# A change to a kernel

A Trainium2 kernel in raw Bass. Each change is traced through the code before it is run; then its result is given, and at the end why.

## The inputs

From the reference program:

~~~python
D_MODEL = 2048
BATCH = 1
SEQ = 256
DEPTH = 1
N_META = 16
CHUNK = 128
Q_BLOCK = 128
RET_HEADS = 8
RET_QK_DIM = 128
RET_V_DIM = 128
MLA_HEADS = 8
MLA_NOPE = 128
MLA_ROPE = 64
MLA_V = 128
MLA_Q_RANK = 512
MLA_KV_RANK = 256
D_MIX = RET_HEADS * RET_V_DIM + MLA_HEADS * MLA_V
IN_SIZES = (RET_HEADS * RET_QK_DIM, RET_HEADS * RET_QK_DIM, RET_HEADS * RET_V_DIM,
            RET_HEADS * RET_V_DIM, MLA_Q_RANK, MLA_KV_RANK, MLA_ROPE)
D_IN = sum(IN_SIZES)
D_FF = 5632
ROPE_THETA = 10000.0
EPS = 1e-6
kernel_name = "hymba_retnet_mla_macaron_sandwich"
_drawn_inputs = setup_inputs
def setup_inputs(seed: int = 0) -> dict:
    key = jax.random.key(seed)
    ks = jax.random.split(key, 24)
    L = DEPTH
    return {
        "x": jax.random.normal(ks[0], (BATCH, SEQ, D_MODEL), jnp.float32),
        "meta_tokens": jax.random.normal(ks[1], (N_META, D_MODEL), jnp.float32),
        "ffn1_pre_norm": _gain(ks[2], (L, D_MODEL)),
        "ffn1_w_gate": _normal(ks[3], (L, D_MODEL, D_FF), D_MODEL),
        "ffn1_w_up": _normal(ks[4], (L, D_MODEL, D_FF), D_MODEL),
        "ffn1_w_down": _normal(ks[5], (L, D_FF, D_MODEL), D_FF),
        "ffn1_post_norm": _gain(ks[6], (L, D_MODEL)),
        "mix_pre_norm": _gain(ks[7], (L, D_MODEL)),
        "w_in": _normal(ks[8], (L, D_MODEL, D_IN), D_MODEL),
        "ret_group_norm": _gain(ks[9], (L, RET_HEADS * RET_V_DIM)),
        "mla_q_norm": _gain(ks[10], (L, MLA_Q_RANK)),
        "mla_w_uq": _normal(ks[11], (L, MLA_Q_RANK, MLA_HEADS * (MLA_NOPE + MLA_ROPE)), MLA_Q_RANK),
        "mla_kv_norm": _gain(ks[12], (L, MLA_KV_RANK)),
        "mla_w_uk": _normal(ks[13], (L, MLA_KV_RANK, MLA_HEADS * MLA_NOPE), MLA_KV_RANK),
        "mla_w_uv": _normal(ks[14], (L, MLA_KV_RANK, MLA_HEADS * MLA_V), MLA_KV_RANK),
        "w_out": _normal(ks[15], (L, D_MIX, D_MODEL), D_MIX),
        "mix_post_norm": _gain(ks[16], (L, D_MODEL)),
        "ffn2_pre_norm": _gain(ks[17], (L, D_MODEL)),
        "ffn2_w_gate": _normal(ks[18], (L, D_MODEL, D_FF), D_MODEL),
        "ffn2_w_up": _normal(ks[19], (L, D_MODEL, D_FF), D_MODEL),
        "ffn2_w_down": _normal(ks[20], (L, D_FF, D_MODEL), D_FF),
        "ffn2_post_norm": _gain(ks[21], (L, D_MODEL)),
    }
def setup_inputs(seed=0):
    import zlib
    import numpy as np
    out = dict(_drawn_inputs(seed))
    spreads = {}
    factors = {'ffn1_pre_norm': 2.695,
     'ffn1_post_norm': 3.858,
     'ret_group_norm': 33.688,
     'mla_q_norm': 8.0,
     'mla_kv_norm': 8.0,
     'mix_post_norm': 11.242,
     'ffn2_pre_norm': 18.984,
     'ffn2_post_norm': 33.92}
    for name, (base, spread) in spreads.items():
        noise = np.random.default_rng([zlib.crc32(name.encode()), seed]).standard_normal(out[name].shape)
        drawn = base * np.exp(spread * noise) if base else spread * noise
        out[name] = __import__('jax').numpy.asarray(drawn.astype(out[name].dtype))
    for name, factor in factors.items():
        out[name] = (out[name] * factor).astype(out[name].dtype)
    return out
~~~

## The kernel

This version passes the check below. Parts that the changes do not touch are left out, as marked.

~~~python
from contextlib import ExitStack
import numpy as np
import concourse.bass as bass
from concourse import mybir
ACT = mybir.ActivationFunctionType
ALU = mybir.AluOpType
AX = mybir.AxisListType
F32 = mybir.dt.float32
F32R = mybir.dt.float32r
P = 128
DM, FF = 2048, 5632
REAL, META = 256, 16
# ... lines 13 to 19 left out
PAIRS = HEADS // 2
# ... lines 21 to 23 left out
SEGS = FF // SEG
FFN_UNITS = 12 * SEGS
PRE_UNITS = 7
PAIR_UNITS = 11
OUT_UNITS = 4
U_FFN = (0, FFN_UNITS + PRE_UNITS + PAIRS * (PAIR_UNITS + OUT_UNITS))
# ... lines 30 to 35 left out
A_MIX = 4 + 4 * SEGS
# ... lines 37 to 44 left out
def pair_unit(p, j):
    if isinstance(p, int):
        return U_MIX + (j if p == 0 else PAIR_UNITS + 15 * (p - 1) + j)
# ... lines 48 to 73 left out
def build(nc, a, out):
    ctx = ExitStack()
    with ctx:
# ... lines 77 to 141 left out
        bank = [ctx.enter_context(nc.psum_tensor(f"bank{i}", [P, 512], F32)) for i in range(8)]
# ... lines 143 to 174 left out
        acc_ready = sem("acc_ready")
# ... lines 176 to 192 left out
        mix_hi_done = sem("mix_hi_done")
# ... lines 194 to 199 left out
        probsT_ready = sem("probsT_ready")
        mla_out = sem("mla_out")
# ... lines 202 to 244 left out
        def _(sp):
            def load(u, u0, halves):
                if not (isinstance(u, int) and u < SLOTS):
# ... lines 248 to 283 left out
            def pair_loads(u, u0, c256, c384, p2):
# ... lines 285 to 296 left out
                if not isinstance(p2, int):
# ... lines 298 to 324 left out
            with sp.Fori(0, PAIRS - 1) as i:
                u0 = U_MIX + PAIR_UNITS
# ... lines 327 to 400 left out
        def _(act_e):
            def copy(o, i):
                return nc.scalar.activation(o, i, ACT.Copy)
            def split(u, u0, kind="full", filled=0):
                act_e.wait_ge(raw_full[u0 % SLOTS], filled + FILL * (u0 // SLOTS + 1))
                if not (isinstance(u, int) and u < SLOTS):
# ... lines 407 to 424 left out
            def square_output(stage, q, n):
                for i in range(4):
                    c = 4 * q + i
                    if q < 3 or i == 3:
                        act_e.wait_ge(acc_ready, A_DONE[stage] + q + 1)
# ... lines 430 to 486 left out
                last = None
                for b in range(P // width):
                    o = b ^ 1
                    last = copy(swap[b * width:(b + 1) * width, 0:n], src[o * width:(o + 1) * width, 0:n])
                last.then_inc(swapped, 1)
            def pair_projections(j, u, r0, h0, first):
                if j in (1, 3, 8, 9):
                    act_e.wait_ge(unit_used, u + j + 1)
                if j == 1:
                    for c in range(2):
                        swap_halves(r0 + c, bank[c], TOK, 64)
                if j == 3:
                    for c in range(2):
                        swap_halves(r0 + 2 + c, bank[2 + c], REAL, 64)
                if j == 7:
                    for c in range(2):
                        act_e.wait_ge(rg_scaled, h0 + c + 1)
                        nc.scalar.activation(ret_gate[:, c, :], ret_gate[:, c, :], ACT.Silu).then_inc(gate_ready, 1)
                if j == 8:
                    for c in range(2):
                        copy(mla_q[:, c, :], bank[c][:, 0:REAL]).then_inc(mq_ready, 1)
                    swap_halves(r0 + 4, bank[2], REAL, 32)
                if j == 9:
                    for c in range(2):
                        copy(mla_k[:, c, :], bank[(3, 0)[c]][:, 0:TOK]).then_inc(mk_ready, 1)
                    for c in range(2):
                        act_e.wait_ge(v_tr, h0 + c + 1)
                        b = bank[(5, 7)[c]]
                        copy(ret_v[:, c, 0:REAL], b[:, 0:REAL])
                        copy(ret_v[0:META, c, REAL:], b[0:META, REAL:3 * P]).then_inc(v_ready, 1)
            def attention(j, h0, m0):
                if j == 1:
                    for c in range(2):
                        act_e.wait_ge(ret_out, h0 + c + 1)
                        copy(ret_o[:, c, :], bank[4 + 2 * c][:, 0:REAL])
                        nc.scalar.activation(ret_sq[:, c, :], bank[4 + 2 * c][:, 0:REAL], ACT.Square).then_inc(ret_sq_done, 1)
                if j == 2:
                    exps(h0)
# ... lines 525 to 541 stand in the diff
                    act_e.wait_ge(neg_max, hd * 2 + (t + 1))
                    nc.scalar.activation(probs[:, t, :], probs[:, t, :], ACT.Exp, bias=small[:, 4 + t:5 + t],
                                         accum_out=small[:, 6 + t:7 + t]).then_inc(exp_done, 1)
            def probs_copy(hd):
                act_e.wait_ge(probs_tr, hd + 1)
                copy(sc[:, 0, 0:3 * P], bank[5][:, 0:3 * P])
                copy(sc[0:META, 0, 3 * P:640], bank[7][0:META, 0:REAL]).then_inc(probsT_ready, 1)
            def mix_hi_ret(h0, m0, c):
                act_e.wait_ge(ret_f, h0 + c + 1)
                copy(dn_hi[:, c, 0:REAL], ret_o[:, c, :]).then_inc(mix_hi_done, 1)
            def mix_hi_mla(hd, c):
                act_e.wait_ge(mla_out, hd + 1)
                copy(dn_hi[:, 2 + c, 0:REAL], bank[4 + 2 * c][:, 0:REAL]).then_inc(mix_hi_done, 1)
            act_e.dma_start(ident[:, :], a["ident"]).then_inc(consts_in, 16)
            for name, at0, rows in (("ffn1_pre_norm", G_PRE[0], KC), ("ffn1_post_norm", G_POST[0], KC),
                                    ("mix_pre_norm", G_PRE[1], KC), ("mix_post_norm", G_POST[1], KC),
                                    ("ffn2_pre_norm", G_PRE[2], KC), ("ffn2_post_norm", G_POST[2], KC),
                                    ("ret_group_norm", G_RET, HEADS), ("mla_q_norm", G_Q, QC),
                                    ("mla_kv_norm", G_KV, CC)):
                act_e.dma_start(gain_rows[at0:at0 + rows, :], a[name].rearrange("o (c p) -> (o c) p", p=P)
                                ).then_inc(consts_in if at0 == 0 else gains_in, 16)
            act_e.dma_start(rope_ret[:, :, :], a["rope_ret"].rearrange("t p n -> p t n")).then_inc(tables_in, 16)
            act_e.dma_start(rope_mla[:, :, :], a["rope_mla"].rearrange("t p n -> p t n")).then_inc(tables_in, 16)
            act_e.dma_start(mask[:, :, :], a["mask"].rearrange("t p n -> p t n")).then_inc(tables_in, 16)
            for c in range(KC):
                if c in UNIT_AT_CHUNK:
                    split(UNIT_AT_CHUNK.index(c), UNIT_AT_CHUNK.index(c))
                if c == 0:
                    act_e.wait_ge(gains_ready, 1)
                operand_hi(0, c, TOK)
            split(3, 3)
            act_e.wait_ge(x_tr, KC)
            act_e.wait_ge(ones_set, 2)
            for c in range(KC):
                square_residual(c, TOK)
            def tail1(u):
                split(u + 2, u + 2, kind="kr" if u + 2 == U_PRE + 2 else "full")
            ffn(0, TOK, tail1)
            std(1, TOK)
            residual_operand(1, TOK)
            def latent_square(before, tiles, n, f):
                for c in range(tiles):
                    act_e.wait_ge(lat_read, before + c + 1)
                    nc.scalar.activation(lat_sq[:, c, 0:n], f[:, c, 0:n], ACT.Square).then_inc(lat_sqd, 1)
            def latent_std(index, rank, n):
                act_e.wait_ge(lat_ms, index + 1)
                nc.scalar.activation(rstd[:, 0:n], bank[7][:, 0:n], ACT.Sqrt, bias=eps, scale=1.0 / rank).then_inc(lat_std, 1)
            def latent_hi(before, tiles, n, f, dst):
                for c in range(tiles):
                    act_e.wait_ge(lat_normed, before + c + 1)
                    copy(dst[:, c, 0:n], f[:, c, 0:n]).then_inc(lat_hi_done, 1)
            for j in range(1, PRE_UNITS):
                u = U_PRE + j
                split(u + 2, u + 2)
                if j == 2:
                    act_e.wait_ge(unit_used, u + 1)
                    swap_halves(0, bank[2], TOK, 32)
                if j == 5:
                    std(2, TOK)
                    latent_square(0, CC, TOK, ckv_f)
            act_e.wait_ge(spilled, 16)
            for j in range(PAIR_UNITS):
                u = U_MIX + j
                split(u + 2, u + 2, kind=pair_kind(j + 2))
                if j == 1:
                    latent_std(0, KV_RANK, TOK)
                    latent_square(CC, QC, REAL, cq_f)
                    latent_hi(0, CC, TOK, ckv_f, ckv_hi)
                if j == 3:
                    latent_std(1, Q_RANK, REAL)
                    latent_hi(CC, QC, REAL, cq_f, cq_hi)
                pair_projections(j, U_MIX, 1, 0, True)
            with act_e.Fori(0, PAIRS - 1) as i:
                u0 = U_MIX + PAIR_UNITS
                u = act_e.snap(i * 15 + u0)
                h0 = act_e.snap(i * 2)
                h1 = act_e.snap(i * 2 + 2)
# ... lines 619 to 629 stand in the diff
            residual_operand(2, REAL)
            last = U_ALL - 1
            def tail2(u):
                if u + 2 <= last:
                    split(u + 2, u + 2)
            ffn(1, REAL, tail2)
            std(5, REAL)
            for b in range(4):
                for t in range(2):
                    act_e.wait_ge(out_tr, 2 * b + t + 1)
                    copy(raw[:, t, b * 512:(b + 1) * 512], bank[4 * t + b][:, :]).then_inc(out_ready, 1)
        @block.tensor
        def _(pe):
            mm = nc.tensor.matmul
            def mm3(o, w, wl, x, xl, first, last):
                mm(o, w, x, start=first, stop=False)
                mm(o, w, xl, start=False, stop=False)
                return mm(o, wl, x, start=False, stop=last)
            def first_unit(u, u0, kh, banks, n, fine, after=None):
                pe.wait_ge(lo_ready, u + 1)
                wh, wl = slot(w_hi, u0, k=8), slot(w_lo, u0, k=8)
                last = None
                for k in range(8):
                    kk = 8 * kh + k
                    pe.wait_ge(hn_ready, fine + kk + 1)
                    for c in range(2):
                        cs = slice(c * P, (c + 1) * P)
                        last = mm3(bank[banks[c]][:, 0:n], wh[:, k, cs], wl[:, k, cs],
                                   hn_hi[:, kk, 0:n], hn_lo[:, kk, 0:n], kk == 0, kk == KC - 1)
                    if k == 7:
                        last.then_inc(unit_used, 1)
                    if after is not None:
                        after(kk)
            def proj_unit(u, u0, kh, banks, n):
                pe.wait_ge(lo_ready, u + 1)
                wh, wl = slot(w_hi, u0, k=8), slot(w_lo, u0, k=8)
                last = None
                for c in range(2):
                    for k in range(8):
                        kk = 8 * kh + k
                        cs = slice(c * P, (c + 1) * P)
                        last = mm3(bank[banks[c]][:, 0:n], wh[:, k, cs], wl[:, k, cs],
                                   hn_hi[:, kk, 0:n], hn_lo[:, kk, 0:n], kk == 0, kk == KC - 1)
                last.then_inc(unit_used, 1)
            def down_unit(u, u0, q, n, tiles=False, second=None):
# ... lines 675 to 684 stand in the diff
                                   k == 0, k == 3)
                    if tiles and i < 3:
                        last.then_inc(tile_done, 1)
                last.then_inc(unit_used, 1)
            def feature_sum(norm, n):
                pe.wait_ge(ssq_ready, norm + 1)
                last = mm(bank[7][:, 0:n], ones[:, :], ssq[:, 0:n], start=True, stop=norm % 2 == 0)
                if norm % 2:
                    for i in range(4):
                        pe.wait_ge(squared, KC * norm + 12 + i + 1)
                        last = mm(bank[7][:, 0:n], ones[:, :], tmp[:, i, 0:n], start=False, stop=i == 3)
                last.then_inc(ms_done, 1)
            def ffn(f, n, after=None):
                U = U_FFN[f]
                ch = 44 * f
                A = A_FFN[f] + 4
                for j in range(8):
                    banks = ((0, 1), (2, 3), (4, 5), (6, 7))[j // 2]
                    if j < 2:
                        first_unit(U + j, U + j, j, banks, n, 2 * KC * f, after if f == 0 else None)
                        continue
                    if j == 2 and f == 0:
                        pe.wait_ge(gains_in, 16 * 8)
                        pe.wait_ge(h_ready, KC)
                        nc.tensor.transpose(bank[7][:, 0:GAINS], gain_rows, ident[0:GAINS, 0:GAINS]).then_inc(gains_tr, 1)
                    if j == 5:
                        if f == 0:
                            pe.wait_ge(gains_ready, 2)
                        feature_sum(4 * f, n)
                    if j == 6:
                        pe.wait_ge(std_done, 4 * f + 1)
                    proj_unit(U + j, U + j, j % 2, banks, n)
                with pe.Fori(0, SEGS - 1) as i:
                    u0 = U + 8
                    u = pe.snap(i * 12 + u0)
                    c0 = pe.snap(i * 4 + (ch + 4))
                    a0 = pe.snap(i * 4 + A)
                    for j in range(4):
                        if j == 0:
                            pe.wait_ge(gate_scaled, c0 - 2)
                            pe.wait_ge(acc_ready, a0)
# ... lines 726 to 728 left out
                    for q in range(4):
# ... lines 730 to 734 left out
                            pe.wait_ge(gate_scaled, c0 + 2)
                            pe.wait_ge(act_done, c0 + 2)
                        if q > 1:
                            pe.wait_ge(acc_ready, a0 + (q - 1))
                        down_unit(u + (4 + q), u0 + 4 + q, q, n,
                                  second=None if q else (act_ready, c0))
                    for j in range(4):
                        if j == 0:
                            pe.wait_ge(acc_ready, a0 + 3)
                        proj_unit(u + (8 + j), u0 + 8 + j, j % 2, ((4, 5), (6, 7))[j // 2], n)
                a0 = A + 4 * (SEGS - 1)
                pe.wait_ge(act_ready, ch + 42)
                pe.wait_ge(gate_scaled, ch + 44)
                pe.wait_ge(act_done, ch + 44)
                for q in range(4):
                    pe.wait_ge(acc_ready, a0 + max(q - 1, 0))
                    u = U + FFN_UNITS - 4 + q
                    down_unit(u, u, q, n, tiles=q == 3, second=None if q else (act_ready, ch + 44))
            def pair_projections(j, u, u0, r0, h0, p0):
                if j < 8:
                    b = ((0, 1), (2, 3))[(j // 2) % 2]
                    n = (TOK, REAL, TOK, REAL)[j // 2]
                    if j == 4:
                        pe.wait_ge(rotated, r0 + 2)
                    if j == 6:
                        pe.wait_ge(rotated, r0 + 4)
                    proj_unit(u + j, u0 + j, j % 2, b, n)
                if j == 8:
                    pe.wait_ge(lo_ready, u + 9)
                    pe.wait_ge(vT_ready, h0 + 2)
                    pe.wait_ge(lat_ready, CC + QC)
                    wh, wl = (slot(r, u0 + 8, k=QC, n=QC * 384) for r in (w_hi, w_lo))
                    last = None
                    for c in range(3):
                        if c == 2:
                            pe.wait_ge(rg_scaled, h0 + 2)
                        for k in range(QC):
                            cs = slice(c * P, (c + 1) * P)
# ... lines 773 to 778 stand in the diff
                            m = META if r == 2 else P
                            last = nc.tensor.transpose(b[0:m, r * P:(r + 1) * P], ret_vT[:, c, r * P:r * P + m], ident[:, :])
                        last.then_inc(v_tr, 1)
                if j == 9:
                    pe.wait_ge(lo_ready, u + 10)
                    wh, wl = (slot(r, u0 + 9, k=CC, n=CC * 256) for r in (w_hi, w_lo))
                    last = None
                    for c in range(2):
                        if c == 1:
                            pe.wait_ge(mq_ready, h0 + 1)
                        for k in range(CC):
                            cs = slice(c * P, (c + 1) * P)
                            last = mm3(bank[(3, 0)[c]][:, 0:TOK], wh[:, k, cs], wl[:, k, cs],
                                       ckv_hi[:, k, 0:TOK], ckv_lo[:, k, 0:TOK], k == 0, k == CC - 1)
                    last.then_inc(unit_used, 1)
                if j == 10:
                    pe.wait_ge(lo_ready, u + 11)
                    wh, wl = (slot(r, u0 + 10, k=CC, n=CC * 256) for r in (w_hi, w_lo))
                    last = None
                    for r in range(3):
                        if r == 0:
                            pe.wait_ge(mq_ready, h0 + 2)
                        if r == 1:
                            pe.wait_ge(rotated, r0 + 5)
                        if r == 2:
                            pe.wait_ge(mk_ready, h0 + 1)
                        o = bank[1 + r][:, 0:REAL]
                        ts = slice(r * P, (r + 1) * P)
                        for k in range(CC):
                            last = mm3(o, ckv_hi[:, k, ts], ckv_lo[:, k, ts], wh[:, k, :], wl[:, k, :],
                                       k == 0, k == CC - 1)
                    last.then_inc(unit_used, 1)
            def values(o, v_real, v_meta, s):
                mm(o[:, 0:REAL], v_real[0], s[:, 0:REAL], start=True, stop=False)
                mm(o[:, P:REAL], v_real[1], s[:, REAL:3 * P], start=False, stop=False)
                return mm(o[:, 0:REAL], v_meta, s[0:META, 3 * P:640], start=False, stop=True)
            def attention(g, h0, r0, p1):
                if g == 0:
                    pe.wait_ge(rotated, r0 + 4)
                    pe.wait_ge(v_ready, h0 + 2)
                    for c in range(2):
                        s, m = bank[4 + 2 * c], bank[5 + 2 * c]
                        k, q = ret_k[:, c, :], ret_q[:, c, :]
                        mm(s[:, 0:REAL], k[:, 0:P], q, start=True, stop=True)
                        mm(s[:, REAL:3 * P], k[:, P:REAL], q[:, P:REAL], start=False, stop=True, skip_group_check=True)
                        mm(m[0:META, 0:REAL], k[:, REAL:TOK], q, start=True, stop=True).then_inc(ret_scores, 1)
                if g == 1:
                    for c in range(2):
                        pe.wait_ge(ret_masked, h0 + c + 1)
                        v = ret_v[:, c, :]
                        values(bank[4 + 2 * c], (v[:, 0:P], v[:, P:REAL]), v[0:META, REAL:3 * P],
                               sc[:, c, :]).then_inc(ret_out, 1)
                if g == 2:
                    for c in range(2):
                        pe.wait_ge(ret_sq_done, h0 + c + 1)
                        mm(bank[4 + 2 * c][:, 0:REAL], ones[:, :], ret_sq[:, c, :], start=True, stop=True).then_inc(ret_ms, 1)
                    mla_s(h0, 0, r0, p1)
                if g == 3:
                    mla_t(h0)
                if g == 4:
                    mla_o(h0, 0)
                    mla_s(h0, 1, r0, p1)
                if g == 5:
                    mla_t(h0 + 1)
                if g == 6:
                    mla_o(h0, 1)
# ... lines 845 to 861 left out
            def mla_o(h0, c):
                pe.wait_ge(probsT_ready, h0 + c + 1)
# ... lines 864 to 876 left out
                for t in range(2):
                    nc.tensor.transpose(b[:, t * P:(t + 1) * P], x_sb[:, t, cs], ident[:, :])
                nc.tensor.transpose(b[:, REAL:TOK], meta_sb[:, cs], ident[0:META, 0:META]).then_inc(x_tr, 1)
            for c in range(X_AHEAD):
                transpose_x(c)
            pe.wait_ge(gains_ready, 1)
            pe.wait_ge(ones_set, 2)
            ffn(0, TOK, after=lambda kk: transpose_x(kk + X_AHEAD) if kk + X_AHEAD < KC else None)
            feature_sum(1, TOK)
            for j in range(2):
                first_unit(U_PRE + j, U_PRE + j, j, (0, 1), TOK, KC)
            u = U_PRE + 2
            pe.wait_ge(lo_ready, u + 1)
            wh, wl = slot(w_hi, u, k=KC), slot(w_lo, u, k=KC)
            for k in range(KC):
                last = mm3(bank[2][:, 0:TOK], wh[:, k, :], wl[:, k, :], hn_hi[:, k, :], hn_lo[:, k, :],
                           k == 0, k == KC - 1)
            last.then_inc(unit_used, 1)
            for j in range(4):
                if j == 2:
                    feature_sum(2, TOK)
                proj_unit(U_PRE + 3 + j, U_PRE + 3 + j, j % 2, ((3, 4), (5, 6))[j // 2], REAL)
            def latent_sum(before, tiles, n):
                for c in range(tiles):
                    pe.wait_ge(lat_sqd, before + c + 1)
                    last = mm(bank[7][:, 0:n], ones[:, :], lat_sq[:, c, 0:n], start=(c == 0), stop=(c == tiles - 1))
                last.then_inc(lat_ms, 1)
            for j in range(PAIR_UNITS):
                if j == 0:
                    pe.wait_ge(lat_read, CC)
                if j == 1:
                    pe.wait_ge(std_done, 3)
                    latent_sum(0, CC, TOK)
                if j == 2:
                    pe.wait_ge(rotated, 1)
                    pe.wait_ge(lat_read, CC + 2)
                if j == 3:
# ... lines 914 to 920 stand in the diff
                h0 = pe.snap(i * 2)
                h1 = pe.snap(i * 2 + 2)
                r0 = pe.snap(i * 5 + 1)
# ... lines 924 to 933 stand in the diff
                    if j in STAGE:
                        attention(STAGE[j], h0, r0, p1)
                for q in range(4):
                    if q == 0:
                        pe.wait_ge(mix_ready, h0 * 2 + 2)
                        pe.wait_ge(v_ready, h1 + 2)
                    if q == 1:
                        pe.wait_ge(mk_ready, h1 + 2)
                        pe.wait_ge(mv_ready, p1 + 1)
                    if q > 1:
                        pe.wait_ge(acc_ready, a0 + (q - 1))
                    down_unit(u + (11 + q), u0 + 11 + q, q, REAL,
                              second=None if q else (mix_ready, h0 * 2 + 4))
            a0 = A_MIX + 4 + 4 * (PAIRS - 1)
            pe.wait_ge(acc_ready, a0)
            pe.wait_ge(mv_ready, PAIRS)
            for g in range(7):
                attention(g, HEADS - 2, 1 + 5 * (PAIRS - 1), PAIRS)
            pe.wait_ge(mix_ready, 4 * PAIRS)
            for q in range(4):
                if q > 1:
                    pe.wait_ge(acc_ready, a0 + q - 1)
                u = U_FFN[1] - 4 + q
                down_unit(u, u, q, REAL, tiles=q == 3)
            feature_sum(3, REAL)
            ffn(1, REAL)
            feature_sum(5, REAL)
            pe.wait_ge(rstd_done, 6)
            for b in range(4):
                for i in range(4):
                    c = 4 * b + i
                    pe.wait_ge(h_ready, 3 * KC + c + 1)
                    for t in range(2):
                        tr = nc.tensor.transpose(bank[4 * t + b][:, i * P:(i + 1) * P], h[:, c, t * P:(t + 1) * P], ident[:, :])
                        if i == 3:
                            tr.then_inc(out_tr, 1)
        @block.vector
        def _(dve):
# ... lines 972 to 985 left out
            def add_group(u, q, ready, n):
                dve.wait_ge(unit_used, u + 1)
                dve.wait_ge(acc_ready, ready)
# ... lines 989 to 993 left out
                last.then_inc(acc_ready, 1)
            def last_units(stage, u, tail):
# ... lines 996 to 1000 left out
                dve.wait_ge(acc_ready, A_DONE[stage])
                for i in range(4):
# ... lines 1003 to 1007 left out
                    tt(t, t, bank[i][:, 0:n], ALU.add).then_inc(tile_added if i < 3 else acc_ready, 1)
# ... lines 1009 to 1029 left out
            def pre_norm(norm, n):
                invert(norm, r_pre, n)
                for q in range(4):
                    nc.vector.memset(acc_t[:, 4 * q:4 * q + 4, :], 0.0).then_inc(acc_ready, 1)
            def ffn(f, n, tail):
                U = U_FFN[f]
                ch = 44 * f
                A = A_FFN[f] + 4
                def gate_scale(u, c0, first_bank):
                    dve.wait_ge(unit_used, u + 1)
                    for c in range(2):
                        if not (isinstance(c0, int) and c0 + c < 2):
                            dve.wait_ge(act_done, c0 + c - 1)
                        tt(sil[:, c, 0:n], bank[first_bank + c][:, 0:n], r_pre[:, 0:n], ALU.mult).then_inc(gate_scaled, 1)
                def up_times(u, c0, first_bank):
                    dve.wait_ge(unit_used, u + 1)
                    for c in range(2):
                        if not (isinstance(c0, int) and c0 + c < 2):
# ... lines 1048 to 1070 left out
                with dve.Fori(0, SEGS - 1) as i:
# ... lines 1072 to 1074 left out
                    a0 = dve.snap(i * 4 + A)
                    for j in range(12):
# ... lines 1077 to 1081 left out
                        if 4 <= j < 8:
                            add_group(u + j, j - 4, a0 + (j - 4 - 3), n)
# ... lines 1084 to 1094 left out
                own.step(tt(swap[:, 0:n], swap[:, 0:n], table[:, 1, 0:n], ALU.mult))
                own.wait()
                last = tt(dst, prod[:, 0:n], swap[:, 0:n], ALU.add)
                if factor is not None:
                    own.step(last)
                    own.wait()
                    last = tt(dst, dst, factor[:, 0:n], ALU.mult)
                last.then_inc(rotated, 1)
                dve.wait_ge(rotated, index + 1)
            def pair_projections(j, u, r0, h0, p0):
                if j == 1:
                    for c in range(2):
                        rotate(r0 + c, bank[c], TOK, rope_ret, ret_k[:, c, :])
                if j == 3:
                    for c in range(2):
                        rotate(r0 + 2 + c, bank[2 + c], REAL, rope_ret, ret_q[:, c, :])
                if j == 5:
                    dve.wait_ge(unit_used, u + 6)
                    for c in range(2):
                        tt(ret_vT[:, c, :], bank[c][:, 0:TOK], r_pre[:, :], ALU.mult).then_inc(vT_ready, 1)
                if j == 7:
                    dve.wait_ge(unit_used, u + 8)
                    for c in range(2):
                        tt(ret_gate[:, c, :], bank[2 + c][:, 0:REAL], r_pre[:, 0:REAL], ALU.mult).then_inc(rg_scaled, 1)
                if j == 8:
                    rotate(r0 + 4, bank[2], REAL, rope_mla, mla_qr)
                if j == 10:
                    dve.wait_ge(unit_used, u + 11)
                    nc.vector.tensor_copy(mla_v[:, 0, :], bank[1][:, 0:REAL])
                    nc.vector.tensor_copy(mla_v[:, 1, :], bank[2][:, 0:REAL])
                    nc.vector.tensor_copy(mla_v[0:META, 2, :], bank[3][0:META, 0:REAL]).then_inc(mv_ready, 1)
            def attention(j, h0, p0):
                if j == 0:
                    dve.wait_ge(decay_in, p0 * 32 + 32)
                    for c in range(2):
                        dve.wait_ge(ret_scores, h0 + c + 1)
                        tt(sc[:, c, 0:3 * P], bank[4 + 2 * c][:, 0:3 * P], decay[:, c, :], ALU.mult)
                        tt(sc[0:META, c, 3 * P:640], bank[5 + 2 * c][0:META, 0:REAL], decay_meta[0:META, c, :], ALU.mult).then_inc(ret_masked, 1)
# ... lines 1133 to 1146 stand in the diff
                    b = bank[(5, 7)[t]][:, 0:TOK]
                    dve.wait_ge(mla_scores, hd * 2 + (t + 1))
                    own.step(stt(out=probs[:, t, :], in0=b, scalar=MLA_SCALE, in1=mask[:, t, :], op0=ALU.mult, op1=ALU.add))
                    own.wait()
                    own.step(nc.vector.reduce_max(small[:, 2 + t:3 + t], probs[:, t, :], AX.X))
                    own.wait()
                    ts(small[:, 4 + t:5 + t], small[:, 2 + t:3 + t], -1.0, None, ALU.mult).then_inc(neg_max, 1)
                for t in range(2):
                    dve.wait_ge(exp_done, hd * 2 + (t + 1))
                    own.step(nc.vector.reciprocal(small[:, 10 + t:11 + t], small[:, 6 + t:7 + t]))
                    own.wait()
                    ts(probs[:, t, :], probs[:, t, :], small[:, 10 + t:11 + t], None, ALU.mult).then_inc(probs_ready, 1)
            def group_norm(h0, p0, c):
                dve.wait_ge(ret_std, h0 + c + 1)
                dve.wait_ge(gate_ready, h0 + c + 1)
                own.step(nc.vector.reciprocal(ret_rs[:, c, :], ret_rs[:, c, :]))
                own.wait()
                own.step(tt(ret_o[:, c, :], ret_o[:, c, :], ret_rs[:, c, :], ALU.mult))
                own.wait()
                stt(out=ret_o[:, c, :], in0=ret_o[:, c, :], scalar=small[:, 8 + c:9 + c], in1=ret_gate[:, c, :],
                    op0=ALU.mult, op1=ALU.mult).then_inc(ret_f, 1)
                dve.wait_ge(mix_hi_done, p0 * 4 + (c + 1))
                tt(dn_lo[:, c, 0:REAL], ret_o[:, c, :], dn_hi[:, c, 0:REAL].bitcast(F32), ALU.subtract).then_inc(mix_ready, 1)
            def mla_lo(h0, p0, c):
                dve.wait_ge(mix_hi_done, p0 * 4 + (c + 3))
                tt(dn_lo[:, 2 + c, 0:REAL], bank[4 + 2 * c][:, 0:REAL], dn_hi[:, 2 + c, 0:REAL].bitcast(F32), ALU.subtract).then_inc(mix_ready, 1)
            split(0, 0)
            dve.wait_ge(gains_tr, 1)
            nc.vector.tensor_copy(gains[:, 0:KC], bank[0][:, 0:KC]).then_inc(gains_ready, 1)
            dve.wait_ge(gains_ready, 1)
            for c in range(KC + 2):
                if c in UNIT_AT_CHUNK[1:]:
                    split(UNIT_AT_CHUNK.index(c), UNIT_AT_CHUNK.index(c))
                if c < KC:
                    dve.wait_ge(x_tr, c + 1)
                    nc.vector.tensor_copy(h[:, c, :], bank[2 + c % X_AHEAD][:, 0:TOK]).then_inc(h_ready, 1)
                if c >= 2:
                    operand_lo(0, c - 2, TOK)
# ... lines 1185 to 1202 left out
                own.step(nc.vector.reciprocal(rstd[:, 0:n], rstd[:, 0:n]))
                own.wait()
                for c in range(tiles):
                    stt(out=f[:, c, 0:n], in0=f[:, c, 0:n], scalar=gains[:, gain + c:gain + c + 1],
                        in1=rstd[:, 0:n], op0=ALU.mult, op1=ALU.mult).then_inc(lat_normed, 1)
                for c in range(tiles):
                    dve.wait_ge(lat_hi_done, before + c + 1)
                    tt(lo[:, c, 0:n], f[:, c, 0:n], hi[:, c, 0:n].bitcast(F32), ALU.subtract).then_inc(lat_ready, 1)
            for j in range(1, PRE_UNITS):
                u = U_PRE + j
                split(u + 2, u + 2)
                if j == 5:
                    pre_norm(2, TOK)
                    latent_read(U_PRE + 1, 0, CC, TOK, (0, 1), ckv_f)
                    rotate(0, bank[2], TOK, rope_mla, mla_kr, r_pre)
                    latent_read(U_PRE + 4, 0, 2, REAL, (3, 4), cq_f)
                    for t in range(2):
                        own.step(tt(rope_ret[:, t, :], rope_ret[:, t, :], r_pre[:, :], ALU.mult))
                if j == 6:
                    latent_read(U_PRE + 6, 2, 2, REAL, (5, 6), cq_f)
            own.wait()
            dve.wait_ge(spilled, 16)
            for j in range(PAIR_UNITS):
                u = U_MIX + j
                split(u + 2, u + 2, kind=pair_kind(j + 2))
                if j == 1:
                    latent_norm(0, 0, CC, TOK, ckv_f, G_KV, ckv_hi, ckv_lo)
                if j == 3:
                    latent_norm(1, CC, QC, REAL, cq_f, G_Q, cq_hi, cq_lo)
                pair_projections(j, U_MIX, 1, 0, 0)
            with dve.Fori(0, PAIRS - 1) as i:
                u0 = U_MIX + PAIR_UNITS
                u = dve.snap(i * 15 + u0)
                h0 = dve.snap(i * 2)
                h1 = dve.snap(i * 2 + 2)
                r0 = dve.snap(i * 5 + 6)
                a0 = dve.snap(i * 4 + (A_MIX + 4))
# ... lines 1240 to 1254 stand in the diff
            def tail(u):
                if u + 2 < U_ALL:
                    split(u + 2, u + 2)
            ffn(1, REAL, tail)
            post_norm(2, REAL)
_INS = ["x", "meta_tokens", "ffn1_pre_norm", "ffn1_w_gate", "ffn1_w_up", "ffn1_w_down",
        "ffn1_post_norm", "mix_pre_norm", "w_in", "ret_group_norm", "mla_q_norm", "mla_w_uq",
        "mla_kv_norm", "mla_w_uk", "mla_w_uv", "w_out", "mix_post_norm", "ffn2_pre_norm",
        "ffn2_w_gate", "ffn2_w_up", "ffn2_w_down", "ffn2_post_norm"]
def kernel(**inputs):
    import concourse.bacc as bacc
    from concourse.bass_utils import run_bass_kernel_spmd
    nc = bacc.Bacc("TRN2", target_bir_lowering=False, num_devices=1)
    arrays, aps = {}, {}
    for name in _INS:
        x = np.ascontiguousarray(inputs[name])
        if x.ndim == 3:
            x = x.reshape(x.shape[1:])
        arrays[f"in_{name}"] = x
    for name, x in constants().items():
        arrays[f"in_{name}"] = x
    for name, x in arrays.items():
        aps[name[3:]] = nc.dram_tensor(name, x.shape, mybir.dt.from_np(x.dtype), kind="ExternalInput").ap()
    out = nc.dram_tensor("out_dram", (REAL, DM), F32, kind="ExternalOutput").ap()
    build(nc, aps, out)
    r = run_bass_kernel_spmd(nc, [arrays], core_ids=[0])
    return r.results[0]["out_dram"].reshape(1, REAL, DM)
~~~

## The check

Each version is built for the chip and then run in the instruction-level simulator with its race detector on. The run must end, and the outputs must be finite and agree with the reference within bounds. A version can fail by a data race, a semaphore race, a deadlock, NaN or inf, wrong values, a read of memory that it has not written, or a refusal by the build. The simulator fills memory that was never written with NaN and refuses most reads of bytes that still belong to an earlier tile.

## Change 1, to the kernel above

~~~diff
--- before.py
+++ after.py
@@ -525,17 +525,17 @@
                     for c in range(2):
                         act_e.wait_ge(ret_ms, h0 + c + 1)
                         nc.scalar.activation(ret_rs[:, c, :], bank[4 + 2 * c][:, 0:REAL], ACT.Sqrt, bias=eps, scale=1.0 / DH).then_inc(ret_std, 1)
-                if j == 3:
-                    mix_hi_ret(h0, m0, 0)
                 if j == 4:
                     probs_copy(h0)
+                    mix_hi_ret(h0, m0, 0)
+                if j == 5:
+                    exps(h0 + 1)
+                if j == 6:
                     mix_hi_ret(h0, m0, 1)
-                if j == 5:
                     mix_hi_mla(h0, 0)
-                    exps(h0 + 1)
                 if j == 7:
                     probs_copy(h0 + 1)
-                if j == 8:
+                if j == 10:
                     mix_hi_mla(h0 + 1, 1)
             def exps(hd):
                 for t in range(2):
@@ -619,11 +619,14 @@
                 r0 = act_e.snap(i * 5 + 6)
                 filled = act_e.snap(i * (15 // SLOTS * FILL))
                 for j in range(15):
+                    if j == 10:
+                        attention(j, h0, 0)
                     split(u + (j + 2), u0 + j + 2, kind=pair_kind(j + 2), filled=filled)
-                    attention(j, h0, 0)
+                    if j != 10:
+                        attention(j, h0, 0)
                     if j < PAIR_UNITS:
                         pair_projections(j, u, r0, h1, False)
-            for j in range(1, 9):
+            for j in range(1, PAIR_UNITS):
                 attention(j, HEADS - 2, 0)
             last_units(1, U_FFN[1] - 4, lambda u: split(u + 2, u + 2))
             std(3, REAL)
@@ -675,10 +678,15 @@
                 pe.wait_ge(lo_ready, u + 1)
                 wh, wl = slot(w_hi, u0, k=4), slot(w_lo, u0, k=4)
                 last = None
-                for i, ks in [(i, ks) for ks in ((0, 1), (2, 3)) for i in range(4)] if second else [(i, range(4)) for i in range(4)]:
+                parts = [(i, range(4)) for i in range(4)]
+                if second:
+                    parts = [(i, ks) for ks in ((0, 1), (2, 3)) for i in (0, 1, 3, 2)]
+                waited = not second
+                for i, ks in parts:
                     o = bank[(4 if q % 2 == 0 else 0) + i][:, 0:n]
-                    if second and i == 0 and ks[0] == 2:
+                    if not waited and (ks[0] == 2 or i == 2):
                         pe.wait_ge(*second)
+                        waited = True
                     for k in ks:
                         cs = slice(i * P, (i + 1) * P)
                         last = mm3(o, wh[:, k, cs], wl[:, k, cs], dn_hi[:, k, 0:n], dn_lo[:, k, 0:n],
@@ -773,6 +781,8 @@
                             last = mm3(bank[c][:, 0:REAL], wh[:, k, cs], wl[:, k, cs], cq_hi[:, k, :], cq_lo[:, k, :],
                                        k == 0, k == QC - 1)
                     last.then_inc(unit_used, 1)
+                    if not isinstance(h0, int):
+                        pe.wait_ge(probsT_ready, h0)
                     for c in range(2):
                         b = bank[(5, 7)[c]]
                         for r in range(3):
@@ -914,7 +924,7 @@
                     pe.wait_ge(lat_std, 1)
                     latent_sum(CC, QC, REAL)
                 pair_projections(j, U_MIX, U_MIX, 1, 0, 0)
-            STAGE = {0: 1, 1: 2, 3: 3, 4: 4, 6: 5, 7: 6}
+            STAGE = {0: 1, 1: 2, 3: 3, 4: 4, 6: 5, 9: 6}
             with pe.Fori(0, PAIRS - 1) as i:
                 u0 = U_MIX + PAIR_UNITS
                 u = pe.snap(i * 15 + u0)
@@ -924,10 +934,11 @@
                 r1 = pe.snap(i * 5 + 6)
                 p1 = pe.snap(i + 1)
                 a0 = pe.snap(i * 4 + (A_MIX + 4))
-                pe.wait_ge(acc_ready, a0)
+                pe.wait_ge(acc_ready, a0 - 1)
                 attention(0, h0, r0, p1)
                 for j in range(PAIR_UNITS):
                     if j == 0:
+                        pe.wait_ge(acc_ready, a0)
                         pe.wait_ge(mk_ready, h0 + 2)
                         pe.wait_ge(mv_ready, p1)
                     pair_projections(j, u, u0, r1, h1, p1)
@@ -1133,14 +1144,14 @@
                     own.step(nc.vector.tensor_copy(small[:, 8:10], gains[:, bass.ds(h0 + G_RET, 2)]))
                 if j == 2:
                     softmax(h0)
-                if j == 3:
+                if j == 4:
                     group_norm(h0, p0, 0)
-                if j == 4:
+                if j == 5:
+                    softmax(h0 + 1)
+                if j == 6:
                     group_norm(h0, p0, 1)
-                if j == 5:
                     mla_lo(h0, p0, 0)
-                    softmax(h0 + 1)
-                if j == 8:
+                if j == 10:
                     mla_lo(h0, p0, 1)
             def softmax(hd):
                 for t in range(2):
@@ -1240,15 +1251,18 @@
                 PER = 27
                 own.turn, own.per, start = i, PER, own.n
                 for j in range(15):
+                    if j == 10:
+                        attention(j, h0, i)
                     split(u + (j + 2), u0 + j + 2, kind=pair_kind(j + 2))
-                    attention(j, h0, i)
+                    if j != 10:
+                        attention(j, h0, i)
                     if j < PAIR_UNITS:
                         pair_projections(j, u, r0, h1, i + 1)
                     else:
                         add_group(u + j, j - 11, a0 + (j - 11 - 3), REAL)
                 assert own.n - start == PER, own.n - start
                 own.n, own.turn = start + PER * (PAIRS - 1), None
-            for j in range(9):
+            for j in range(PAIR_UNITS):
                 attention(j, HEADS - 2, PAIRS - 1)
             last_units(1, U_FFN[1] - 4, lambda u: split(u + 2, u + 2))
             post_norm(1, REAL)
~~~

### Trace

1. The hunks, in order.
 - ACT `attention`: `mix_hi_ret(.,0)` moves j=3→4 (after `probs_copy`), `mix_hi_ret(.,1)` 4→6, `mix_hi_mla(h0,0)` 5→6, `mix_hi_mla(h0+1,1)` 8→10. Touches dn_hi, banks 4 and 6, mix_hi_done.
 - ACT loop: at j=10 attention precedes split; the epilogue runs j=1..10.
 - PE `down_unit` with `second`: tile order 0,1,3,2, and the wait comes at tile 2 of the first half.
 - PE projection j=8: new wait `probsT_ready >= h0` before the transposes into banks 5 and 7.
 - PE STAGE: g=6 moves from j=7 to j=9 (bank 6, mla_out).
 - PE loop head: `acc_ready` a0 becomes a0-1 before attention(0); a0 is waited at j=0.
 - DVE `attention`: group_norm 0 3→4, group_norm 1 4→6, mla_lo 0 5→6, mla_lo 1 8→10; the loop and epilogue match ACT.

2. Do mix_hi_done targets still match? ACT order per pair is ret0 (j=4), ret1 (j=6), mla0 (j=6), mla1 (j=10), giving 4p+1 to 4p+4. DVE waits `p0 * 4 + (c + 1)` for c=0,1 and `p0 * 4 + (c + 3)` for c=0,1, in the same order. Pair 0 gives 1,2,3,4 and pair 3 gives 13,14,15,16. mix_ready then counts gn0, gn1, mla0, mla1 as before.

3. Could ACT and DVE block each other at j=4? ACT first needs `probs_tr >= h0+1`, from PE stage 3 after unit 3, which uses softmax(h0) from DVE j=2. DVE j=4 runs group_norm 0, which needs ret_std (ACT j=2) and gate_ready (previous pair's j=7), increments ret_f, then waits mix_hi_done. ACT's copy waits only on that ret_f. No cycle. At j=5, exps(h0+1) and softmax(h0+1) need mla_scores from PE j=4, whose mla_o waits probsT_ready from ACT j=4. At j=6, gn1 precedes ret1 and mla0 needs mla_out from PE j=4. The order is satisfiable.

4. Do moved DVE reads collide with later writes? group_norm 1 reads ret_gate[:,1] at j=6; the next writer is DVE j=7 `tt(ret_gate...)`. Between them DVE waits mix_hi_done, which ACT raises after waiting ret_f from that very read, so the read has completed. `small[:, 8 + c]` must survive softmax(h0+1) and exps(h0+1): together they write columns 2..7 and 10..11 only. The count of `own` steps is unchanged, so 27 holds.

5. Does g=6 at j=9 break anything? mla_o(h0,1) writes bank 6 (the bank that mix_hi_mla reads for c=1), and its body after `pe.wait_ge(probsT_ready, h0 + c + 1)` is left out. Unit 9 writes banks 3 and 0, unit 10 banks 1..3, unit 8 banks 0..2, transposes 5 and 7. Bank 6 is free there. Its probs operand in sc is next written by DVE attention(0) of the next pair, after `ret_scores` from a later PE instruction. mla_v is rewritten at DVE j=10 after `unit_used >= u+11`, raised by unit 10, behind mla_o in program order; the Trainium skill states that matmuls start and complete in program order. mla_q and mla_k were last needed at PE j=4.

6. Are banks 5 and 7 safe for the v transposes at j=8? Formerly mla_o(h0,1) at j=7 waited for probs_copy(h0+1), which reads both banks. That wait now comes after j=8. The added `pe.wait_ge(probsT_ready, h0)` receives h1 = 2i+2: at i=0 it is 2, meaning heads 0 and 1 copied; at i=2 it is 6. Copies come one per head, so the guard is exact. In the prologue h0 is the int 0 and no probs exist yet. The wait cannot deadlock: probs_copy(h0+1) is at ACT j=7 before that step's rg_scaled wait, and needs PE stage 5 at j=6.

7. Can ACT or DVE at j=10 stall PE? ACT waits mla_out h0+2, issued by PE at j=9. PE there needs `lo_ready` u+10 (DVE split of u+9 at j=7) and mq_ready (ACT j=8). PE j=10 needs `lo_ready` u+11, split at j=8; down unit 0 needs u+12, split at j=9. All precede attention(10), so putting it before split(u+12) only delays unit 12, which PE reaches after mla_out. ACT j=9 copies wait v_tr from j=8 and `unit_used` u+10, neither behind mla_out. No cycle.

8. Is down unit q=0 safe now that bank 6 is read as late as j=10? PE starts at `mix_ready >= h0*2+2`, so dn chunks 0 and 1 are ready, and `v_ready >= h1+2`. Tile order with banks: 4, 5, 7, then 6.
 - Bank 4: ACT mix_hi_mla 0 is at j=6, ahead of v_ready on the same FIFO and also confirmed through mix_hi_done to DVE. The DVE read by mla_lo 0 at j=6 precedes split(u+11) at j=9, whose lo_ready PE waited.
 - Banks 5 and 7: last read by the ret_v copies, covered by v_ready.
 - Bank 6: tile 2 triggers `not waited and (ks[0] == 2 or i == 2)`, waiting mix_ready h0*2+4, which follows mla_lo 1 and, through mix_hi_done, ACT's read. This is exactly the new hazard, and the reordering covers it.
 Chunks 2,3 come after the same wait. Each bank still starts at k=0 and stops at k=3, in a separate bank.

9. Does the shared `down_unit` harm the FFN? There `second` is `(act_ready, c0)`; the wait moves earlier, from after four tiles to after three, in the same unit. Bank 7 already preceded the wait before, and no tile lost one. What act_ready's producer needs lies before this unit, since the old wait sat inside it too. With `second=None`, `waited` is True and the order is 0..3, so the `tiles` increments for q=3 are intact.

10. Does a0-1 expose banks at the loop head? Count a0 means every add of the previous pair is done, as `acc_ready, a0 + (q - 1)` at q=2 asks for a0+1 after add q=0. So a0-1 leaves only q=3 outstanding, in banks 0..3. attention(0) writes banks 4..7, whose q=2 contents are drained. Unit 0 writes banks 0 and 1 only after the restored `pe.wait_ge(acc_ready, a0)`. At i=0, a0-1 counts three of four memsets; banks 5 and 7 are covered by v_ready. The add of q=3 waits only on its own unit and previous counts, so j=0 is reachable.

11. Epilogue: PE runs g=0..6, ACT j=1..10, DVE j=0..10, so the j=10 calls exist on both sides. PE then waits `mix_ready >= 4*PAIRS`, which mla_lo 1 completes. The bodies of mla_s and mla_t are left out; nothing printed gives them a dependency on the moved counters.

12. No fault is left standing. The riskiest access is the down unit overwriting bank 6 while ACT and DVE may still read it; the `i == 2` wait on mix_ready closes it. Next is bank 5/7 reuse at j=8, closed by the probsT_ready wait. The forecast is a pass, with residual doubt in the unprinted mla_s, mla_t and SP lines.

Verdict before the run: it passes the check (chance of passing: 89 in 100).

### Result

The version passed the check.

## Why change 1 passed

A near version failed with a data race:

~~~text
PsumBankConflict: PSUM bank conflict (core 0): PE WRITE(bank6) and the earlier Activation READ(bank6) both use PSUM bank 6, partitions 0-31, and nothing orders them: the earlier instruction is Activation instruction #430 and engine PE is only synchronized with Activation instructions through #428.
Prior Instruction I-1681 : ACT Activation wait:S[mla_out]>=R[Activation_tmp_1536] out=[dt.float32r@dn_hi_set+816:[[1088, 128], [1, 256]]] in=[dt.float32@bank6_set:[[512, 128], [1, 256]], 0, 1, 0] func=ActivationFunctionType.Copy  update:S[mix_hi_done]++1
[cut]
~~~

From that version to this one:

~~~diff
--- before.py
+++ after.py
@@ -620,6 +620,9 @@
                 filled = act_e.snap(i * (15 // SLOTS * FILL))
                 for j in range(15):
+                    if j == 10:
+                        attention(j, h0, 0)
                     split(u + (j + 2), u0 + j + 2, kind=pair_kind(j + 2), filled=filled)
-                    attention(j, h0, 0)
+                    if j != 10:
+                        attention(j, h0, 0)
                     if j < PAIR_UNITS:
                         pair_projections(j, u, r0, h1, False)
@@ -676,8 +679,13 @@
                 wh, wl = slot(w_hi, u0, k=4), slot(w_lo, u0, k=4)
                 last = None
-                for i, ks in [(i, ks) for ks in ((0, 1), (2, 3)) for i in range(4)] if second else [(i, range(4)) for i in range(4)]:
+                parts = [(i, range(4)) for i in range(4)]
+                if second:
+                    parts = [(i, ks) for ks in ((0, 1), (2, 3)) for i in (0, 1, 3, 2)]
+                waited = not second
+                for i, ks in parts:
                     o = bank[(4 if q % 2 == 0 else 0) + i][:, 0:n]
-                    if second and i == 0 and ks[0] == 2:
+                    if not waited and (ks[0] == 2 or i == 2):
                         pe.wait_ge(*second)
+                        waited = True
                     for k in ks:
                         cs = slice(i * P, (i + 1) * P)
@@ -1244,6 +1252,9 @@
                 own.turn, own.per, start = i, PER, own.n
                 for j in range(15):
+                    if j == 10:
+                        attention(j, h0, i)
                     split(u + (j + 2), u0 + j + 2, kind=pair_kind(j + 2))
-                    attention(j, h0, i)
+                    if j != 10:
+                        attention(j, h0, i)
                     if j < PAIR_UNITS:
                         pair_projections(j, u, r0, h1, i + 1)
~~~

The easiest break is bank 6 in the down projection's first unit. In the loop, `mix_hi_mla(h0 + 1, 1)` and `mla_lo(h0, p0, 1)` now read bank 6 at j=10. Before the change they ran at j=8, so the later `v_ready` (ACT j=9) and `lo_ready` (DVE split at j=9) ordered both reads before PE's unit q=0. At j=10 neither signal covers them.

The code's guard is `if not waited and (ks[0] == 2 or i == 2):` with order `(0, 1, 3, 2)`. PE writes banks 4, 5 and 7, then waits `mix_ready >= h0*2+4` before bank 6. `mla_lo 1` raises that count only after `mix_hi_done`, so both reads have finished.

The near version kept order 0,1,2,3 and waited only at `i == 0 and ks[0] == 2`, after tile 2 had started bank 6. Its message names the ACT read of bank 6 that writes `dn_hi_set+816`: three rows of 272, so chunk 3, which is `mix_hi_mla(.,1)`. The PE write is not identified; likely it is tile 2 of q=0.

The two moves of `attention` ahead of `split` at j=10 add no such order, since q=0 needs only the split made at j=9. The rule that PE's write must be ordered after ACT's read of the same bank and quadrant comes from the message, and the Trainium skill's PSUM page agrees.

The trace in hindsight. The forecast was right. Step 8 decided it: it named bank 6 as the new hazard and closed it with the `i == 2` wait on `mix_ready`. 

Recounted: `mix_hi_done` targets 1 to 4 and 13 to 16; `probsT_ready` 2 at i=0 and 6 at i=2; `lo_ready` u+10, u+11 and u+12 from splits at j=7, 8 and 9; a0-1 leaving only the q=3 add, banks 0 to 3.

Steps 5 and 11 lean on left-out bodies of `mla_s`, `mla_t` and `mla_o`. The pass settles that doubt for the simulator only; a chip run is not run.

To carry over. When a PSUM read moves later past the signals that used to order it, find the next PE write to that bank and check that its wait stands before the first tile touching the bank, not only before the operands it was added for.
